# A change to a kernel

A Trainium2 kernel in raw Bass for eight cores. Each change is traced through the code before it is run; then its result is given, and at the end why.

## The inputs

From the reference program:

~~~python
D_MODEL = 1024
BATCH = 4
SEQ = 4096
DEPTH = 1
N_Q_HEADS = 8
N_KV_HEADS = 2
HEAD_DIM = 64
ATTN_WIDTH = N_Q_HEADS * HEAD_DIM
KV_WIDTH = N_KV_HEADS * HEAD_DIM
WINDOW = 128
BLOCK = 128
ROPE_DIM = HEAD_DIM // 4
ROPE_THETA = 500000.0
SSM_WIDTH = D_MODEL // 2
SSM_GROUP = 16
N_SSM_GROUPS = SSM_WIDTH // SSM_GROUP
SSM_STATE = 64
N_DIRS = 2
DT_MIN = 1e-3
DT_MAX = 1e-1
MIX_WIDTH = ATTN_WIDTH + SSM_WIDTH
IN_WIDTH = ATTN_WIDTH + 2 * KV_WIDTH + SSM_WIDTH
D_FF = 2816
CONV_WIDTH = 3
EPS = 1e-6
F32 = jnp.float32
def setup_inputs(seed: int = 0) -> dict:
    key = jax.random.key(seed)
    ks = jax.random.split(key, 24)
    G, P, C = N_SSM_GROUPS, SSM_STATE, SSM_GROUP
    nrm = lambda k, shape: jax.random.normal(k, shape, dtype=F32)
    x = nrm(ks[0], (BATCH, SEQ, D_MODEL))
    norm_mix_g = 1.0 + 0.02 * nrm(ks[1], (DEPTH, D_MODEL))
    w_in = nrm(ks[2], (DEPTH, D_MODEL, IN_WIDTH)) * D_MODEL ** -0.5
    n_idx = jnp.arange(P, dtype=F32)
    a_re = -0.5 + 0.01 * nrm(ks[3], (DEPTH, N_DIRS, G, P))
    a_im = math.pi * n_idx + 0.01 * nrm(ks[4], (DEPTH, N_DIRS, G, P))
    log_step = jax.random.uniform(ks[5], (DEPTH, N_DIRS, G), dtype=F32,
                                  minval=math.log(DT_MIN), maxval=math.log(DT_MAX))
    b_re = nrm(ks[6], (DEPTH, N_DIRS, G, P, C)) * (2.0 * C) ** -0.5
    b_im = nrm(ks[7], (DEPTH, N_DIRS, G, P, C)) * (2.0 * C) ** -0.5
    c_re = nrm(ks[8], (DEPTH, N_DIRS, G, C, P)) * P ** -0.5
    c_im = nrm(ks[9], (DEPTH, N_DIRS, G, C, P)) * P ** -0.5
    d_skip = 0.5 * nrm(ks[10], (DEPTH, G, C))
    w_glu = nrm(ks[11], (DEPTH, SSM_WIDTH, SSM_WIDTH)) * SSM_WIDTH ** -0.5
    sink = 0.5 * nrm(ks[12], (DEPTH, N_Q_HEADS))
    norm_attn_g = 1.0 + 0.02 * nrm(ks[13], (DEPTH, ATTN_WIDTH))
    norm_ssm_g = 1.0 + 0.02 * nrm(ks[14], (DEPTH, SSM_WIDTH))
    w_out = nrm(ks[15], (DEPTH, MIX_WIDTH, D_MODEL)) * MIX_WIDTH ** -0.5
    norm_ffn_g = 1.0 + 0.02 * nrm(ks[16], (DEPTH, D_MODEL))
    w_up = nrm(ks[17], (DEPTH, D_MODEL, 2 * D_FF)) * D_MODEL ** -0.5
    conv_w = nrm(ks[18], (DEPTH, CONV_WIDTH, 2 * D_FF)) * CONV_WIDTH ** -0.5
    conv_b = 0.02 * nrm(ks[19], (DEPTH, 2 * D_FF))
    w_down = nrm(ks[20], (DEPTH, D_FF, D_MODEL)) * D_FF ** -0.5
    norm_final_g = 1.0 + 0.02 * nrm(ks[21], (D_MODEL,))
    return {"x": x, "norm_mix_g": norm_mix_g, "w_in": w_in, "a_re": a_re, "a_im": a_im,
            "log_step": log_step, "b_re": b_re, "b_im": b_im, "c_re": c_re, "c_im": c_im,
            "d_skip": d_skip, "w_glu": w_glu, "sink": sink, "norm_attn_g": norm_attn_g,
            "norm_ssm_g": norm_ssm_g, "w_out": w_out, "norm_ffn_g": norm_ffn_g, "w_up": w_up,
            "conv_w": conv_w, "conv_b": conv_b, "w_down": w_down, "norm_final_g": norm_final_g}
~~~

## The kernel

This version passes the check below. Parts that the changes do not touch are left out, as marked.

~~~python
import contextlib
import numpy as np
import concourse.bass as bass
import concourse.mybir as mybir
from concourse.bass_utils import run_bass_kernel_spmd
F32 = mybir.dt.float32
BF16 = mybir.dt.bfloat16
I32 = mybir.dt.int32
ALU = mybir.AluOpType
AF = mybir.ActivationFunctionType
ADD, SUB, MUL, MIN, MAX = ALU.add, ALU.subtract, ALU.mult, ALU.min, ALU.max
D = 1024
# ... lines 13 to 21 left out
TWO_PI = float(2.0 * np.pi)
PI = float(np.pi)
# ... lines 24 to 39 left out
class Area:
    def __init__(self, nc, lo_kb, hi_kb):
        self.nc, self.cur = nc, SB_BASE + int(lo_kb * 1024)
        self.hi = min(SB_END, SB_BASE + int(hi_kb * 1024))
    def alloc(self, name, shape, dt):
        nbytes = int(np.prod(shape[1:])) * (2 if dt == BF16 else 4)
        nbytes = (nbytes + 63) // 64 * 64
        assert self.cur + nbytes <= self.hi, (name, shape, self.cur, nbytes, self.hi)
        t = self.nc.alloc_sbuf_tensor_at(name, list(shape), dt, offset=self.cur)
        self.cur += nbytes
        return t
    def pair(self, name, shape, dt, n=2):
        return [self.alloc(f"{name}{i}", shape, dt) for i in range(n)]
# ... lines 53 to 59 left out
        before, self.emptied[i] = self.emptied[i], emptied_by
# ... lines 61 to 63 left out
def build_once(known):
# ... lines 65 to 69 left out
    pos_d = din("pos", [1, 513])
    win_d = din("w_in", [D, 1280])
    gains_d = din("gains", [1, 3584])
    gcol_d = din("gcol", [128, 12])
    are_d = din("are", [128, 32])
    aim_d = din("aim", [128, 32])
    ls_d = din("ls", [128, 32])
# ... lines 77 to 82 left out
    sink_d = din("sink", [1, 8])
    wout_d = din("w_out", [D, D])
    wup_d = din("w_up", [D, 2 * DFF])
    cw_d = din("cw", [128, 3 * 44])
    cb_d = din("cb", [128, 44])
    wdn_d = din("w_down", [DFF, D])
    ident_d = din("ident", [128, 128])
    rmat_d = din("rmat", [128, 128])
    ifr_d = din("ifr", [128, 1])
    msk_d = din("msk", [128, 256])
    sidx_d = din("sidx", [1, 256])
# ... lines 94 to 101 left out
    def semaphore(name):
        return stack.enter_context(nc.semaphore(name))
    pe_done, dve_done, act_done, pool_done = (semaphore(n) for n in ("pe_done", "dve_done", "act_done", "pool_done"))
# ... lines 105 to 107 left out
    def dve_up(*key):
        return ev.note("dve", key)
# ... lines 110 to 115 left out
    def dve_at(*key):
        return ev.at("dve", key)
    def act_at(*key):
        return ev.at("act", key)
# ... lines 120 to 122 left out
    ident_f = fixed.alloc("ident_f", [128, 128], F32)
    ident = fixed.alloc("ident", [128, 128], BF16)
    rmat_f = fixed.alloc("rmat_f", [128, 128], F32)
    rmat = fixed.alloc("rmat", [128, 128], BF16)
    msk_f = fixed.alloc("msk_f", [128, 256], F32)
    msk = fixed.alloc("msk", [128, 256], BF16)
    ifr = fixed.alloc("ifr", [128, 1], F32)
    esink = fixed.alloc("esink", [128, 8], F32)
    cw = fixed.alloc("cw", [128, 132], F32)
    cb = fixed.alloc("cb", [128, 44], F32)
    epsc = fixed.alloc("epsc", [128, 1], F32)
    onec = fixed.alloc("onec", [128, 1], F32)
    step = fixed.alloc("step", [128, 4], F32)
    gcol = fixed.alloc("gcol", [128, 12], F32)
    nst = fixed.alloc("nst", [128, 3, 32], F32)
    stat = fixed.alloc("stat", [128, 128], F32)
    bbar = Area(nc, 5.5, 9.5).alloc("bbar", [128, 2, 512], F32)
    g_fin = Area(nc, 5.5, 9.5).alloc("g_fin", [128, D], F32)
    ncraw = Area(nc, 9.5, 13.5).alloc("ncraw", [128, 2, 512], F32)
    wglu_bf = Area(nc, 9.5, 13.5).alloc("wglu_bf", [128, 4, 512], BF16)
    braw = Area(nc, 13.5, 17.5).alloc("braw", [128, 2, 512], F32)
# ... lines 144 to 147 left out
    prm_area = Area(nc, 196.25, 207.8)
    prm = prm_area.alloc("prm", [128, 21, 32], F32)
    (P_ARE, P_AIM, P_DT, P_ER, P_TH, P_C, P_S, P_LR, P_LI, P_T0, P_T1, P_T2, P_CR, P_CI, P_R16, P_T3,
     P_T4, P_T5, P_T6, P_T7, P_F16) = range(21)
    pri = prm_area.alloc("pri", [128, 32], I32)
    PW = prm_area.alloc("PW", [128, 2, 32, 17], F32)
    sidx = prm_area.alloc("sidx", [128, 256], F32)
    Cbf = prm_area.alloc("Cbf", [128, 2, 32, 16], BF16)
    def P(i):
# ... lines 157 to 163 stand in the diff
    cosT = pj.pair("cosT", [128, 512], F32)
    sinT = pj.pair("sinT", [128, 512], F32)
    rta = pj.alloc("rta", [128, 512], F32)
    rtb = pj.alloc("rtb", [128, 512], F32)
    qst = pj.pair("qst", [128, 4, 512], BF16)
    kst = pj.pair("kst", [128, 512], BF16)
    vst = [Area(nc, lo, lo + 2).alloc(f"vst{i}", [128, 4, 130], BF16) for i, lo in enumerate((17.5, 51.5))]
    ma = Area(nc, 19.5, 51.5)
    Mc = ma.pair("Mc", [128, 2, 4, 2, 16, 16], BF16, 4)
# ... lines 173 to 180 left out
    ang = sc.alloc("ang", [128, 4, 256], F32)
# ... lines 182 to 184 left out
    angb = an_area.alloc("angb", [128, 513], F32)
    angi = an_area.alloc("angi", [128, 513], I32)
    angs = an_area.pair("angs", [128, 513], F32)
    mm = Area(nc, 180.25, 196.25).pair("mm", [128, 4, 256], F32, 4)
# ... lines 189 to 220 left out
    TW = 410
# ... lines 222 to 229 left out
    x2 = fd.pair("x2", [128, D], F32)
    yo = fd.pair("yo", [128, D], F32)
# ... lines 232 to 235 left out
    pst = Banks([wide[:, i, :] for i in (4, 5)])
    ps_s = Banks([wide[:, 2 * i:2 * i + 2, :] for i in range(2)])
    psq = Banks([wide[:, i, :] for i in (4, 5)])
# ... lines 239 to 244 stand in the diff
    Yg_out = [semaphore(f"Yg_out{i}") for i in range(NYG)]
    ys_in = semaphore("ys_in")
    w_late = semaphore("w_late")
# ... lines 248 to 254 stand in the diff
    k_out = [semaphore(f"k_out{i}") for i in range(2)]
    v_out = [semaphore(f"v_out{i}") for i in range(2)]
    qkv_in = semaphore("qkv_in")
    xc_in = [semaphore(f"xc_in{i}") for i in range(3)]
    wst_late = semaphore("wst_late")
    g_late = semaphore("g_late")
    x1_out = [semaphore(f"x1_out{i}") for i in range(3)]
    wub_in = [semaphore(f"wub_in{i}") for i in range(4)]
    wdn_in = semaphore("wdn_in")
    wdn_late = semaphore("wdn_late")
    x1r_in = [semaphore(f"x1r_in{i}") for i in range(2)]
    y_out = [semaphore(f"y_out{i}") for i in range(2)]
# ... lines 267 to 271 left out
    def tensor_program(pe):
# ... lines 273 to 290 left out
        def rotated(g, c):
            nn = qkv_tiles(g) * 128
            rows = 128 if c == 0 else 32
            src = qst[g % 2][:, 0, 0:nn] if c == 0 else kst[g % 2][:, 0:nn]
            pr = place["r", g, c] = f_bank("dve", "rtb", g, c)
            pe.wait_ge(act_done, act_at("q", g, c))
            pe.matmul(pr[0:rows, 0:nn], rmat[:, 0:rows], src, start=True, stop=True).then_inc(pe_done, pe_up("r", g, c))
        for j in range(4):
            turned_tile(0, j)
        for g in range(8):
            hT = hTs[g % 2]
            nn = qkv_tiles(g) * 128 if g < NQKV_G else 0
            if g:
                pe.wait_ge(act_done, act_at("hT", g, 0 if g <= NQKV_G else 2))
                pe.wait_ge(dve_done, dve_at("hT", g, 1 if g <= NQKV_G else 3))
            if nn:
                for c in (0, 4):
                    pf = place["q", g, c] = f_bank("dve", "rta", g, c)
                    for k in range(8):
                        if g == 0 and c == 0:
                            if k == 0:
                                pe.wait_ge(act_done, act_at("hT", 0, 2))
# ... lines 313 to 355 left out
        def turned_weights(c):
            M = Mc[c]
            for d in range(2):
                pe.wait_ge(dve_done, dve_at("M", c, d))
                for hf in range(2):
                    pb = place["wb", c, d, hf] = b_bank("act", "wb", c, d, hf)
                    for i in range(8):
                        q, ri, sub = 2 * hf + i // 4, i // 2 % 2, i % 2
# ... lines 364 to 427 left out
        def outputs(c):
            pe.wait_ge(dve_done, dve_at("P", c, 1))
            pe.wait_ge(act_done, act_at("T0", c, 1))
            U, T, W = Ub[c % 2], Tt[c % 2], Wc[c]
# ... lines 432 to 563 left out
        pe.wait_ge(act_done, act_at("h2T", 16))
        pe.wait_ge(pool_done, pool_at("h2T0"))
        for p in range(NPAIR):
            for t in range(NT):
                t0 = t * TW
# ... lines 569 to 585 left out
                    ins = pe.matmul(pf[:], actT[:, p, n * 128:(n + 1) * 128], wdn[p][:, hf * 512:(hf + 1) * 512],
                                    start=(p == 0), stop=(p == NPAIR - 1))
                ins.then_inc(pe_done, pe_up("dn", n, hf))
# ... lines 589 to 599 stand in the diff
            v.wait_ge(dve_done, ev.count["dve"])
        def tt(out, a, b, op, *key):
            v.tensor_tensor(out=out, in0=a, in1=b, op=op).then_inc(dve_done, dve_up(*key))
        def ts(out, a, s1, s2, op0, op1, *key):
# ... lines 604 to 707 stand in the diff
            ap = PW[:, ri, 16 * d + 4 * c:16 * d + 4 * c + 4, lo:lo + 16]
            return qkc(ap if up else ap[:, :, ::-1], 3)
        def coeff(t, ri, d, c):
            at = 256 * d + 64 * c
            return qkc(t[:, ri, at:at + 64].rearrange("p (q c) -> p q c", c=16), 2)
        mk = [m[:].rearrange("p q (k c) -> p q k c", c=16) for m in mm]
        def to_states(c, d, ri):
            lr, li = power(0, d, c, 0, d == 1), power(1, d, c, 0, d == 1)
            br, bi = coeff(bbar, ri, d, c), coeff(bbar, 1 - ri, d, c)
            ta, tb = mk[2 * ri], mk[2 * ri + 1]
            settled()
            tt(ta, lr, br, MUL, "M_a", c, d, ri)
            tt(tb, li, bi, MUL, "M_b", c, d, ri)
            after("M_b", c, d, ri)
            tt(Mc[c][:, d, :, ri, :, :], ta, tb, ADD if ri else SUB, *(("M", c, d) if ri else ("M_r", c, d)))
        def from_states(c):
            for d in range(2):
# ... lines 725 to 727 left out
                lr, li = power(0, d, c, 1, d == 0), power(1, d, c, 1, d == 0)
# ... lines 729 to 738 left out
        def norm_group(g):
            gs = slice(4 * g, 4 * g + 4)
            v.wait_ge(act_done, act_at("rms", g))
            v.reciprocal(out=nst[:, 2, gs], in_=nst[:, 1, gs]).then_inc(dve_done, dve_up("rstd", g))
# ... lines 743 to 747 left out
        def odd_transposed(g, j):
# ... lines 749 to 751 left out
            v.tensor_copy(out=hTs[g % 2][:, :, j * 128:(j + 1) * 128],
                          in_=place["tr", g, j][:].rearrange("p (k t) -> p k t", k=8)).then_inc(dve_done, dve_up("hT", g, j))
# ... lines 754 to 762 left out
        def rotated(g, c):
            n, rows = qkv_tiles(g) * 128, slice(0, 128 if c == 0 else 32)
            out = qst[g % 2][rows, 0, 0:n] if c == 0 else kst[g % 2][rows, 0:n]
            v.wait_ge(act_done, act_at("q", g, c))
            if c == 0:
                after("sinT", g)
# ... lines 769 to 772 left out
            tt(rta[rows, 0:n], place["q", g, c][rows, 0:n], cosT[g % 2][rows, 0:n], MUL, "rta", g, c)
            v.wait_ge(pe_done, pe_at("r", g, c))
# ... lines 775 to 815 stand in the diff
            if d == 0:
                br, bi = bu_ps[0][:, :, 0:n], bu_ps[1][:, :, 0:n]
            else:
                br, bi = bu_ps[0][:, :, ::-1], bu_ps[1][:, :, ::-1]
            m = [t[:, :, 0:n] for t in mm]
            v.wait_ge(act_done, act_at("tab", c, d))
            v.wait_ge(pe_done, pe_at("bu", c, d, 0))
            settled()
            tt(m[0], br, cs[:], MUL, "mm", c, d, 0)
# ... lines 825 to 832 left out
            for ri in range(2):
                after("wr" if ri == 0 else "wi", c, d)
                for q in range(4):
                    rho = prm[:, P_R16, 16 * d + 4 * c + q:16 * d + 4 * c + q + 1].to_broadcast([128, n])
                    v.tensor_tensor_scan(out=mm[2 * ri + 1][:, q, 0:n], data0=rho, data1=mm[2 * ri][:, q, 0:n], initial=0.0,
                                         op0=MUL, op1=ADD).then_inc(dve_done, dve_up("z", c, d, ri, q))
# ... lines 839 to 857 left out
        v.wait_ge(act_done, act_at("u", 7, 3))
        v.memset(Pr[0][:, :, :, 0:1], 0.0).then_inc(dve_done, dve_up("Pr0"))
        v.memset(skips[:], 0.0).then_inc(dve_done, dve_up("skips0"))
        v.memset(Ew[:], 0.0).then_inc(dve_done, dve_up("Ew0"))
        after("Ew0")
        v.tensor_copy(out=Ew[:, 112:240], in_=ident[:]).then_inc(dve_done, dve_up("Ew"))
        v.wait_ge(b_in, 96)
        for e in range(2):
            rows = slice(64 * e, 64 * e + 16)
# ... lines 867 to 872 stand in the diff
            if c < 3:
                from_states(c + 1)
        def masked(n):
            for kb in (n - 1, n + 1):
                if kb >= 0:
                    m = msk[:, 0:128] if kb == n - 1 else msk[:, 128:256]
                    pt = PT[n % 2][kb - n + 1][:].rearrange("p g (j t) -> p (g j) t", j=4)
                    v.wait_ge(act_done, act_at("p", n, kb))
                    tt(pt, pt, m.unsqueeze(1).to_broadcast([128, 8, 128]), MUL, "p", n, kb)
        def attended(n):
            h = n % 2
            for g in range(2):
# ... lines 885 to 889 left out
                v.reciprocal(out=rd, in_=rd).then_inc(dve_done, dve_up("rden", n, g))
# ... lines 891 to 896 left out
            v.scalar_tensor_tensor(out=mixed[h][:], in0=attn[h][:], scalar=1.0, in1=attn[h][:], op0=MUL, op1=MUL,
                                   accum_out=bst[:, B_SQA, n:n + 1]).then_inc(dve_done, dve_up("sqa", n))
        def attn_mixed(n):
            h = n % 2
            v.wait_ge(act_done, act_at("rsa", n))
            stt(mixed[h][:], attn[h][:], bst[:, B_RSA, n:n + 1], g_att[:], MUL, MUL, "mixa", n)
        def gated(t):
            w = min(64, NO - 64 * t)
            for co in range(4):
                v.wait_ge(act_done, act_at("sig", t, co))
# ... lines 907 to 909 left out
        def residual(n):
# ... lines 911 to 915 left out
            for hf in range(2):
                v.wait_ge(pe_done, pe_at("x1", n, hf))
                cols = slice(hf * 512, (hf + 1) * 512)
                stt(x1[i][:, cols], place["x1", n, hf][:], bst[:, B_RS, n:n + 1], xc[i][:, cols], MUL, ADD, "x1", n, hf)
        def normed_residual(n):
            v.wait_ge(act_done, act_at("rsf", n))
# ... lines 922 to 928 stand in the diff
            gated(t)
            if t == 1:
                v.wait_ge(wst_late, 16)
                for k in range(4):
                    ts(wout_bf[:, 4 + k, :], wst_ssm[:, k, :], gcol[:, k:k + 1], None, MUL, ALU.bypass, "wout", k)
# ... lines 934 to 944 left out
        for p in range(NPAIR):
            for t in range(NT):
                n = min(TW, T_OWN - t * TW)
                i = (p * NT + t) % NC
                for gv in range(2):
                    ch = gv * NPAIR + p
                    c, pf = cv[i][gv], place["up", p, t, gv]
                    v.wait_ge(act_done, act_at("tap1", p, t, gv))
# ... lines 953 to 955 left out
        def sums(n):
            h = n % 2
            v.wait_ge(x1r_in[h], 16 * (n // 2 + 1))
            if n >= 2:
                v.wait_ge(act_done, act_at("sqo", n - 2))
# ... lines 961 to 966 left out
        def normed_sums(n):
            h = n % 2
            s = stat4(28 + n % 4)
            v.wait_ge(act_done, act_at("sqo", n))
            ts(s[:, 1:2], s[:, 0:1], 1.0 / D, EPS, MUL, ADD, "mso", n)
            v.wait_ge(act_done, act_at("rmso", n))
            v.reciprocal(out=s[:, 3:4], in_=s[:, 2:3]).then_inc(dve_done, dve_up("rstdo", n))
# ... lines 974 to 983 left out
    def scalar_program(a):
        def after(*key):
# ... lines 986 to 1003 stand in the diff
                if g:
                    a.wait_ge(pe_done, pe_at("tr", g - 1, j))
                act(hbs[j][:], xts[j][:], AF.Square, "sq", g, j, accum_out=nst[:, 0, 4 * g + j:4 * g + j + 1])
            after("sq", g, 3)
            act(nst[:, 1, 4 * g:4 * g + 4], nst[:, 0, 4 * g:4 * g + 4], AF.Sqrt, "rms", g, scale=1.0 / D, bias=epsc[:, 0:1])
        def even_transposed(g, j):
            a.wait_ge(pe_done, pe_at("tr", g, j))
            if g >= 2:
                a.wait_ge(pe_done, pe_at(*(("v", g - 2, qkv_tiles(g - 2) - 1) if g - 2 < NQKV_G else ("u", g - 2, 3))))
            act(hTs[g % 2][:, :, j * 128:(j + 1) * 128], place["tr", g, j][:].rearrange("p (k t) -> p k t", k=8), AF.Copy,
                "hT", g, j)
        def stored(g, c):
            nn = qkv_tiles(g) * 128
            if g >= 2 and c == 0:
                a.wait_ge(q_out[g % 2], 16 * (g // 2))
# ... lines 1019 to 1030 stand in the diff
                stored(g, 0)
                stored(g, 4)
            for c in range(4):
                a.wait_ge(pe_done, pe_at("u", g, c))
                act(uJ[:, c, :, g * 64:(g + 1) * 64], place["u", g, c][:].rearrange("p (n j) -> p j n", j=8), AF.Copy,
# ... lines 1036 to 1038 left out
            if g < NQKV_G:
# ... lines 1040 to 1048 left out
                for j in range(qkv_tiles(g)):
                    a.wait_ge(pe_done, pe_at("v", g, j))
                    act(vst[g % 2][:, j, :].rearrange("p (g d) -> p g d", g=2)[:, :, 0:64],
                        place["v", g, j][:, 0:128].rearrange("p (g d) -> p g d", g=2), AF.Copy, "v", g, j)
            if g < 6:
                squares(g + 2)
        def turns(c, d):
# ... lines 1056 to 1061 stand in the diff
            after("turns_a", c, d, 3)
            act(angn[:, :, 0:n], ang[:, :, 0:n], AF.Copy, "turns_i", c, d)
            after("turns_i", c, d)
            act(angf[:, :, 0:n], angn[:, :, 0:n], AF.Copy, "turns", c, d)
# ... lines 1066 to 1076 left out
        def to_states(c, d):
            if c:
                a.wait_ge(pe_done, pe_at("bu", c - 1, d, 1))
            for hf in range(2):
                a.wait_ge(pe_done, pe_at("wb", c, d, hf))
                act(WB[d][:, 2 * hf:2 * hf + 2, :, :, :].rearrange("p q r s x -> p (q r s x)"), place["wb", c, d, hf][:], AF.Copy,
                    "wb", c, d, hf)
        def within(c):
# ... lines 1085 to 1092 left out
            T = Tt[c % 2]
# ... lines 1094 to 1107 left out
        a.wait_ge(dve_done, dve_at("ncraw"))
# ... lines 1109 to 1140 left out
        def power_of(out, in_, key, n, scale, bias=None):
# ... lines 1142 to 1213 left out
        for p in range(NPAIR):
            for t in range(NT):
# ... lines 1216 to 1219 left out
                for gv in range(2):
                    ch = gv * NPAIR + p
                    a.wait_ge(pe_done, pe_at("up", p, t, gv))
                    act(cv[k % NC][gv][:, 0:n], place["up", p, t, gv][:, 1:n + 1], AF.Identity, "tap1", p, t, gv,
                        scale=cw[:, 44 + ch:45 + ch], bias=cb[:, ch:ch + 1])
# ... lines 1225 to 1227 left out
        for n in range(16):
# ... lines 1229 to 1231 left out
            if n:
                after("sqo", n - 1)
            act(jk[:], x2[h][:], AF.Square, "sqo", n, accum_out=s[:, 0:1])
# ... lines 1235 to 1240 stand in the diff
            n, sp = qkv_tiles(gr), gr % 2
            cols = slice(gr * 512, gr * 512 + n * 128)
            g.wait_ge(dve_done, dve_at("rot", gr, 4))
            if gr == 0:
                g.wait_ge(pool_done, pool_at("vst", 1))
            g.wait_ge(act_done, act_at("v", gr, n - 1))
# ... lines 1247 to 1249 left out
            g.dma_start(out=vs_d[:, gr * 4:gr * 4 + n, :], in_=vst[sp][:, 0:n, :]).then_inc(v_out[sp], 16)
# ... lines 1251 to 1255 left out
        def fraction(c, d):
            n = NC16 if d == 0 else 256
            g.wait_ge(act_done, act_at("turns", c, d))
            g.tensor_tensor(out=ang[:, :, 0:n], in0=ang[:, :, 0:n], in1=angf[:, :, 0:n], op=SUB).then_inc(
# ... lines 1260 to 1272 left out
        g.wait_ge(act_done, act_at("Cbf", 1))
# ... lines 1274 to 1294 left out
        g.wait_ge(act_done, act_at("rsf", 16))
# ... lines 1296 to 1298 left out
        for p in range(NPAIR):
            for t in range(NT):
# ... lines 1301 to 1308 left out
                g.wait_ge(act_done, act_at("silu", p, t))
                g.wait_ge(dve_done, dve_at("tap2", p, t, 1))
                g.tensor_tensor(out=actT[:, p, t * TW:t * TW + n], in0=cv[k % NC][0][:, 0:n], in1=cv[k % NC][1][:, 0:n],
                                op=MUL).then_inc(pool_done, pool_up("actT", p, t))
        g.wait_ge(pe_done, pe_at("up", NPAIR - 1, NT - 1, 1))
# ... lines 1314 to 1328 stand in the diff
                if gr:
                    s.wait_ge(dve_done, dve_at("hb", gr - 1, j))
# ... lines 1331 to 1347 stand in the diff
            for c in range(4):
                s.dma_start(out=us_d[c * 128:(c + 1) * 128, :, 64 * g0:64 * g1], in_=uJ[:, c, :, 64 * g0:64 * g1]).then_inc(
                    u_out, 16)
# ... lines 1351 to 1360 left out
        for e in range(2):
            s.dma_start(out=dskc[64 * e:64 * e + 16, :], in_=dsk_d[:, :]).then_inc(b_in, 16)
# ... lines 1363 to 1371 left out
        for c in range(4):
            if c == 1:
                s.wait_ge(dve_done, dve_at("bbar"))
                s.dma_start(out=g_ffn[:], in_=gains_d[:, G_FFN:G_FFN + D].partition_broadcast(128)).then_inc(gains_in, 16)
                s.dma_start(out=g_att[:], in_=gains_d[:, G_ATT:G_ATT + 512].partition_broadcast(128)).then_inc(gains_in, 16)
            if c == 3:
# ... lines 1378 to 1387 left out
                s.dma_start(out=g_fin[:], in_=gains_d[:, G_FIN:G_FIN + D].partition_broadcast(128)).then_inc(g_late, 16)
            for g in range(8):
                s.wait_ge(act_done, act_at("gelu", c, g))
# ... lines 1391 to 1400 left out
        s.wait_ge(act_done, act_at("gelu", 3, 7))
# ... lines 1402 to 1431 left out
def _consts():
# ... lines 1433 to 1439 left out
    ifr = np.zeros((128, 1), np.float32)
    base = np.power(np.float32(500000.0), -np.arange(8, dtype=np.float32) / np.float32(8.0)).astype(np.float32)
    for r in range(128):
        ifr[r, 0] = base[r % 8] / np.float32(TWO_PI)
    kk = np.arange(128)[:, None]
    qq = np.arange(128)[None, :]
    msk = np.concatenate([(kk >= qq), (kk <= qq)], axis=1).astype(np.float32)
    return ident, rmat, ifr, msk
_NC_CACHE = {}
def _prep_inputs(inp, dbg=False):
    f = lambda a: np.ascontiguousarray(np.asarray(a, dtype=np.float32))
    x = f(inp["x"])
    w_in = f(inp["w_in"][0])
# ... lines 1453 to 1457 left out
    ident, rmat, ifr, msk = _consts()
# ... lines 1459 to 1463 left out
    shared = dict(
        w_in=w_in_r, gains=np.ascontiguousarray(gains),
        gcol=np.ascontiguousarray(np.concatenate([f(inp["norm_ssm_g"][0]).reshape(4, 128),
# ... lines 1467 to 1469 left out
        cb=np.ascontiguousarray(f(inp["conv_b"][0]).reshape(44, 128).T),
        w_down=f(inp["w_down"][0]), ident=ident, rmat=rmat, ifr=ifr, msk=msk,
        sidx=np.arange(256, dtype=np.float32)[None, :])
# ... lines 1473 to 1479 left out
    for h in range(2):
# ... lines 1481 to 1483 left out
        per_half.append(dict(
            are=ep(a_re[sl]), aim=ep(a_im[sl]), ls=ep(lst[sl]),
            bre=ep_b(b_re[sl]), bim=ep_b(b_im[sl]), cre=ep_c(c_re[sl]), cim=ep_c(c_im[sl]),
            cw=np.ascontiguousarray(cwh.reshape(3, 44, 128).transpose(2, 0, 1).reshape(128, 132)),
# ... lines 1488 to 1512 left out
~~~

## The check

Each version is built for the chip and then run in the instruction-level simulator with its race detector on. The run must end, and the outputs must be finite and agree with the reference within bounds. A version can fail by a data race, a semaphore race, a deadlock, NaN or inf, wrong values, a read of memory that it has not written, or a refusal by the build. The simulator fills memory that was never written with NaN and refuses most reads of bytes that still belong to an earlier tile. The race detector takes semaphore waits and drains, with what follows from them, as order. Queue order serves between TensorE's matmuls and transposes, except in the row-tile case below; on another engine it does not order a compute instruction's write after an earlier compute instruction's read, whatever the distance. It also counts as data races, when nothing orders them, two engines on one PSUM bank and 32-partition quadrant, reads included; two matmuls from different row tiles of one tiling mode into one bank and quadrant; and two Pool instructions in which different Q7 cores both read or both write the same 16 partitions, the cores being counted from each operand's start partition. A wait on an engine's compute instruction covers its earlier compute instructions. Most reads of SBUF or PSUM bytes last written under another tensor's name are refused, padding included.

## Change 1, to the kernel above

~~~diff
--- before.py
+++ after.py
@@ -157,7 +157,8 @@
         return prm[:, i, :]
     pj = Area(nc, 87.5, 180.25)
     w_in_bf = pj.alloc("w_in_bf", [128, 8, 1280], BF16)
-    wst = pj.pair("wst", [128, 1280], F32) + Area(nc, 180.25, 190.25).pair("wst_", [128, 1280], F32)
+    wst = (pj.pair("wst", [128, 1280], F32) + Area(nc, 180.25, 190.25).pair("wst_", [128, 1280], F32)
+           + Area(nc, 55.5, 75.5).pair("wstu", [128, 1280], F32, 4))
     xts = pj.pair("xt", [128, D], F32, 4)
     hbs = pj.pair("hb", [128, D], BF16, 4)
     hTs = pj.pair("hT", [128, 8, 512], BF16)
@@ -239,6 +240,8 @@
     psb = Banks([nc.alloc_psum_tensor(f"psb{i}", [128, 1024], BF16) for i in range(2)])
     place = {}
     const_in = semaphore("const_in")
+    late_in = semaphore("late_in")
+    log_in = semaphore("log_in")
     mask_in = semaphore("mask_in")
     u_out = semaphore("u_out")
     U_in = [semaphore(f"U_in{i}") for i in range(2)]
@@ -248,7 +251,7 @@
     gains_in = semaphore("gains_in")
     param_in = semaphore("param_in")
     b_in = semaphore("b_in")
-    wst_in = [semaphore(f"wst_in{i}") for i in range(4)]
+    wst_in = [semaphore(f"wst_in{i}") for i in range(8)]
     pos_in = semaphore("pos_in")
     xt_in = [semaphore(f"xt_in{i}") for i in range(4)]
     q_out = [semaphore(f"q_out{i}") for i in range(2)]
@@ -589,11 +592,9 @@
     def vector_program(v):
         v.memset(epsc[:], EPS).then_inc(dve_done, dve_up("epsc"))
         v.memset(onec[:], 1.0).then_inc(dve_done, dve_up("onec"))
-        v.wait_ge(const_in, 16 * 7)
+        v.wait_ge(const_in, 16 * 3)
         v.tensor_copy(out=ident[:], in_=ident_f[:]).then_inc(dve_done, dve_up("ident"))
         v.tensor_copy(out=rmat[:], in_=rmat_f[:]).then_inc(dve_done, dve_up("rmat"))
-        v.wait_ge(mask_in, 16)
-        v.tensor_copy(out=msk[:], in_=msk_f[:]).then_inc(dve_done, dve_up("msk"))
         def after(*key):
             v.wait_ge(dve_done, dve_at(*key))
         def settled():
@@ -604,104 +605,6 @@
             v.tensor_scalar(out=out, in0=a, scalar1=s1, scalar2=s2, op0=op0, op1=op1).then_inc(dve_done, dve_up(*key))
         def stt(out, a, s, b, op0, op1, *key):
             v.scalar_tensor_tensor(out=out, in0=a, scalar=s, in1=b, op0=op0, op1=op1).then_inc(dve_done, dve_up(*key))
-        v.wait_ge(pos_in, 16)
-        ts(angb[:], angb[:], ifr[:, 0:1], None, MUL, ALU.bypass, "an")
-        after("an")
-        v.tensor_copy(out=angi[:], in_=angb[:]).then_inc(dve_done, dve_up("an_i"))
-        after("an_i")
-        tt(angb[:], angb[:], angi[:], SUB, "an_r")
-        v.wait_ge(act_done, act_at("dt"))
-        settled()
-        tt(P(P_T0), P(P_ARE), P(P_DT), MUL, "are_dt")
-        settled()
-        tt(P(P_TH), P(P_AIM), P(P_DT), MUL, "th")
-        settled()
-        ts(P(P_T1), P(P_TH), 1.0 / TWO_PI, None, MUL, ALU.bypass, "turns")
-        settled()
-        v.tensor_copy(out=pri[:], in_=P(P_T1)).then_inc(dve_done, dve_up("turns_i"))
-        settled()
-        v.tensor_copy(out=P(P_T2), in_=pri[:]).then_inc(dve_done, dve_up("turns_f"))
-        settled()
-        stt(P(P_T1), P(P_T2), -TWO_PI, P(P_TH), MUL, ADD, "ang")
-        settled()
-        ts(P(P_T1), P(P_T1), PI, -PI, MIN, MAX, "ang2")
-        settled()
-        tt(P(P_T4), P(P_ARE), P(P_ARE), MUL, "are2")
-        settled()
-        tt(P(P_T5), P(P_AIM), P(P_AIM), MUL, "aim2")
-        settled()
-        tt(P(P_T4), P(P_T4), P(P_T5), ADD, "lam2")
-        settled()
-        v.reciprocal(out=P(P_T3), in_=P(P_T4)).then_inc(dve_done, dve_up("rlam2"))
-        settled()
-        ts(P(P_T4), P(P_TH), 16.0 / TWO_PI, None, MUL, ALU.bypass, "f16")
-        settled()
-        v.tensor_copy(out=pri[:], in_=P(P_T4)).then_inc(dve_done, dve_up("f16_i"))
-        settled()
-        v.tensor_copy(out=P(P_T5), in_=pri[:]).then_inc(dve_done, dve_up("f16_f"))
-        settled()
-        tt(P(P_F16), P(P_T4), P(P_T5), SUB, "F16")
-        v.wait_ge(act_done, act_at("an_h"))
-        tt(angs[1][:], angs[1][:], angs[1][:], MUL, "an_h2")
-        after("an_h2")
-        ts(cosT[0][:], angs[1][:, 0:512], -2.0, 1.0, MUL, ADD, "cosT", 0)
-        ts(step[:, 1:2], angs[1][:, 512:513], -2.0, 1.0, MUL, ADD, "step_c")
-        v.tensor_copy(out=step[:, 0:1], in_=angs[0][:, 512:513]).then_inc(dve_done, dve_up("step_s"))
-        ts(step[:, 2:3], angs[0][:, 512:513], -1.0, None, MUL, ALU.bypass, "step_n")
-        v.tensor_copy(out=sinT[0][:], in_=angs[0][:, 0:512]).then_inc(dve_done, dve_up("sinT", 0))
-        v.wait_ge(act_done, act_at("half_sin"))
-        settled()
-        tt(P(P_T2), P(P_T2), P(P_T2), MUL, "half_sin2")
-        settled()
-        ts(P(P_C), P(P_T2), -2.0, 1.0, MUL, ADD, "cos")
-        settled()
-        tt(P(P_LR), P(P_ER), P(P_C), MUL, "lr")
-        settled()
-        tt(P(P_LI), P(P_ER), P(P_S), MUL, "li")
-        settled()
-        tt(P(P_T4), P(P_ER), P(P_ER), MUL, "r2")
-        settled()
-        tt(P(P_T4), P(P_T4), P(P_T4), MUL, "r4")
-        settled()
-        tt(P(P_T4), P(P_T4), P(P_T4), MUL, "r8")
-        settled()
-        tt(P(P_R16), P(P_T4), P(P_T4), MUL, "r16")
-        settled()
-        ts(P(P_T0), P(P_LR), -1.0, None, ADD, ALU.bypass, "lr1")
-        settled()
-        tt(P(P_T1), P(P_T0), P(P_ARE), MUL, "c1")
-        settled()
-        tt(P(P_T2), P(P_LI), P(P_AIM), MUL, "c2")
-        settled()
-        tt(P(P_T1), P(P_T1), P(P_T2), ADD, "c3")
-        settled()
-        tt(P(P_CR), P(P_T1), P(P_T3), MUL, "cr")
-        settled()
-        tt(P(P_T1), P(P_LI), P(P_ARE), MUL, "c4")
-        settled()
-        tt(P(P_T2), P(P_T0), P(P_AIM), MUL, "c5")
-        settled()
-        tt(P(P_T1), P(P_T1), P(P_T2), SUB, "c6")
-        settled()
-        tt(P(P_CI), P(P_T1), P(P_T3), MUL, "ci")
-        settled()
-        v.memset(PW[:, 0, :, 0:1], 1.0).then_inc(dve_done, dve_up("pw00"))
-        v.memset(PW[:, 1, :, 0:1], 0.0).then_inc(dve_done, dve_up("pw01"))
-        v.tensor_copy(out=PW[:, 0, :, 1], in_=P(P_LR)).then_inc(dve_done, dve_up("pw10"))
-        v.tensor_copy(out=PW[:, 1, :, 1], in_=P(P_LI)).then_inc(dve_done, dve_up("pw", 1))
-        pwt = [hTs[1][:, k, :].bitcast(F32) for k in range(4)]
-        for k in (1, 2, 4, 8):
-            ar, ai = PW[:, 0, :, 1:k + 1], PW[:, 1, :, 1:k + 1]
-            br, bi = (PW[:, ri, :, k:k + 1].to_broadcast([128, 32, k]) for ri in range(2))
-            s0, s1, s2, s3 = (t[:, 0:32 * k].rearrange("p (q k) -> p q k", k=k) for t in pwt)
-            settled()
-            tt(s0, ar, br, MUL, "pw_a", k)
-            tt(s1, ai, bi, MUL, "pw_b", k)
-            tt(s2, ar, bi, MUL, "pw_c", k)
-            tt(s3, ai, br, MUL, "pw_d", k)
-            settled()
-            tt(PW[:, 0, :, k + 1:2 * k + 1], s0, s1, SUB, "pw_r", k)
-            tt(PW[:, 1, :, k + 1:2 * k + 1], s2, s3, ADD, "pw", 2 * k)
         def qkc(ap, ax):
             return ap.unsqueeze(ax).to_broadcast([128, 4, 16, 16])
         def power(ri, d, c, lo, up):
@@ -775,41 +678,158 @@
             tt(rtb[rows, 0:n], place["r", g, c][rows, 0:n], sinT[g % 2][rows, 0:n], MUL, "rtb", g, c)
             after("rtb", g, c)
             tt(out, rta[rows, 0:n], rtb[rows, 0:n], ADD, "rot", g, c)
+        def positions():
+            v.wait_ge(pos_in, 32)
+            ts(angb[:], angb[:], ifr[:, 0:1], None, MUL, ALU.bypass, "an")
+            after("an")
+            v.tensor_copy(out=angi[:], in_=angb[:]).then_inc(dve_done, dve_up("an_i"))
+            after("an_i")
+            tt(angb[:], angb[:], angi[:], SUB, "an_r")
+        def rates():
+            v.wait_ge(param_in, 32)
+            v.wait_ge(act_done, act_at("dt"))
+            settled()
+            tt(P(P_T0), P(P_ARE), P(P_DT), MUL, "are_dt")
+            settled()
+            tt(P(P_TH), P(P_AIM), P(P_DT), MUL, "th")
+            settled()
+            ts(P(P_T1), P(P_TH), 1.0 / TWO_PI, None, MUL, ALU.bypass, "turns")
+            settled()
+            v.tensor_copy(out=pri[:], in_=P(P_T1)).then_inc(dve_done, dve_up("turns_i"))
+            settled()
+            v.tensor_copy(out=P(P_T2), in_=pri[:]).then_inc(dve_done, dve_up("turns_f"))
+            settled()
+            stt(P(P_T1), P(P_T2), -TWO_PI, P(P_TH), MUL, ADD, "ang")
+            settled()
+            ts(P(P_T1), P(P_T1), PI, -PI, MIN, MAX, "ang2")
+            settled()
+            tt(P(P_T4), P(P_ARE), P(P_ARE), MUL, "are2")
+            settled()
+            tt(P(P_T5), P(P_AIM), P(P_AIM), MUL, "aim2")
+            settled()
+            tt(P(P_T4), P(P_T4), P(P_T5), ADD, "lam2")
+            settled()
+            v.reciprocal(out=P(P_T3), in_=P(P_T4)).then_inc(dve_done, dve_up("rlam2"))
+            settled()
+            ts(P(P_T4), P(P_TH), 16.0 / TWO_PI, None, MUL, ALU.bypass, "f16")
+            settled()
+            v.tensor_copy(out=pri[:], in_=P(P_T4)).then_inc(dve_done, dve_up("f16_i"))
+            settled()
+            v.tensor_copy(out=P(P_T5), in_=pri[:]).then_inc(dve_done, dve_up("f16_f"))
+            settled()
+            tt(P(P_F16), P(P_T4), P(P_T5), SUB, "F16")
+        def first_tables():
+            v.wait_ge(act_done, act_at("an_h"))
+            tt(angs[1][:], angs[1][:], angs[1][:], MUL, "an_h2")
+            after("an_h2")
+            ts(cosT[0][:], angs[1][:, 0:512], -2.0, 1.0, MUL, ADD, "cosT", 0)
+            ts(step[:, 1:2], angs[1][:, 512:513], -2.0, 1.0, MUL, ADD, "step_c")
+            v.tensor_copy(out=step[:, 0:1], in_=angs[0][:, 512:513]).then_inc(dve_done, dve_up("step_s"))
+            ts(step[:, 2:3], angs[0][:, 512:513], -1.0, None, MUL, ALU.bypass, "step_n")
+            v.tensor_copy(out=sinT[0][:], in_=angs[0][:, 0:512]).then_inc(dve_done, dve_up("sinT", 0))
+        def transition():
+            v.wait_ge(act_done, act_at("half_sin"))
+            settled()
+            tt(P(P_T2), P(P_T2), P(P_T2), MUL, "half_sin2")
+            settled()
+            ts(P(P_C), P(P_T2), -2.0, 1.0, MUL, ADD, "cos")
+            settled()
+            tt(P(P_LR), P(P_ER), P(P_C), MUL, "lr")
+            settled()
+            tt(P(P_LI), P(P_ER), P(P_S), MUL, "li")
+            settled()
+            tt(P(P_T4), P(P_ER), P(P_ER), MUL, "r2")
+            settled()
+            tt(P(P_T4), P(P_T4), P(P_T4), MUL, "r4")
+            settled()
+            tt(P(P_T4), P(P_T4), P(P_T4), MUL, "r8")
+            settled()
+            tt(P(P_R16), P(P_T4), P(P_T4), MUL, "r16")
+            settled()
+            ts(P(P_T0), P(P_LR), -1.0, None, ADD, ALU.bypass, "lr1")
+            settled()
+            tt(P(P_T1), P(P_T0), P(P_ARE), MUL, "c1")
+            settled()
+            tt(P(P_T2), P(P_LI), P(P_AIM), MUL, "c2")
+            settled()
+            tt(P(P_T1), P(P_T1), P(P_T2), ADD, "c3")
+            settled()
+            tt(P(P_CR), P(P_T1), P(P_T3), MUL, "cr")
+            settled()
+            tt(P(P_T1), P(P_LI), P(P_ARE), MUL, "c4")
+            settled()
+            tt(P(P_T2), P(P_T0), P(P_AIM), MUL, "c5")
+            settled()
+            tt(P(P_T1), P(P_T1), P(P_T2), SUB, "c6")
+            settled()
+            tt(P(P_CI), P(P_T1), P(P_T3), MUL, "ci")
+            settled()
+        def powers():
+            v.memset(PW[:, 0, :, 0:1], 1.0).then_inc(dve_done, dve_up("pw00"))
+            v.memset(PW[:, 1, :, 0:1], 0.0).then_inc(dve_done, dve_up("pw01"))
+            v.tensor_copy(out=PW[:, 0, :, 1], in_=P(P_LR)).then_inc(dve_done, dve_up("pw10"))
+            v.tensor_copy(out=PW[:, 1, :, 1], in_=P(P_LI)).then_inc(dve_done, dve_up("pw", 1))
+            pwt = [t[:, h:h + 256] for t in (rta, rtb) for h in (0, 256)]
+            for k in (1, 2, 4, 8):
+                ar, ai = PW[:, 0, :, 1:k + 1], PW[:, 1, :, 1:k + 1]
+                br, bi = (PW[:, ri, :, k:k + 1].to_broadcast([128, 32, k]) for ri in range(2))
+                s0, s1, s2, s3 = (t[:, 0:32 * k].rearrange("p (q k) -> p q k", k=k) for t in pwt)
+                settled()
+                tt(s0, ar, br, MUL, "pw_a", k)
+                tt(s1, ai, bi, MUL, "pw_b", k)
+                tt(s2, ar, bi, MUL, "pw_c", k)
+                tt(s3, ai, br, MUL, "pw_d", k)
+                settled()
+                tt(PW[:, 0, :, k + 1:2 * k + 1], s0, s1, SUB, "pw_r", k)
+                tt(PW[:, 1, :, k + 1:2 * k + 1], s2, s3, ADD, "pw", 2 * k)
+        def scaled_inputs():
+            v.wait_ge(b_in, 64)
+            ts(ncraw[:], ncraw[:], -1.0, None, MUL, ALU.bypass, "ncraw")
+            def v3(ap):
+                return ap.rearrange("p (a c) -> p a c", c=16)
+            def bc(ap):
+                return ap.unsqueeze(2).to_broadcast([128, 32, 16])
+            t0, t1, t2, t3 = (v3(m[:].rearrange("p q n -> p (q n)")[:, 0:512]) for m in mm)
+            tt(t0, v3(braw[:, 0, :]), bc(P(P_CR)), MUL, "bb_a")
+            tt(t1, v3(braw[:, 1, :]), bc(P(P_CI)), MUL, "bb_b")
+            tt(t2, v3(braw[:, 1, :]), bc(P(P_CR)), MUL, "bb_c")
+            tt(t3, v3(braw[:, 0, :]), bc(P(P_CI)), MUL, "bb_d")
+            after("bb_d")
+            tt(v3(bbar[:, 0, :]), t0, t1, SUB, "bb_r")
+            tt(v3(bbar[:, 1, :]), t2, t3, ADD, "bbar")
+        def weights_scaled(kc):
+            v.wait_ge(wst_in[kc], 16)
+            ts(w_in_bf[:, kc, :], wst[kc][:], gcol[:, 4 + kc:5 + kc], None, MUL, ALU.bypass, "w_in", kc)
         norm_group(0)
         odd_transposed(0, 1)
+        weights_scaled(1)
         odd_transposed(0, 3)
-        for kc in (1, 3, 5, 7):
-            v.wait_ge(wst_in[kc % 4], 16 * (kc // 4 + 1))
-            ts(w_in_bf[:, kc, :], wst[kc % 4][:], gcol[:, 4 + kc:5 + kc], None, MUL, ALU.bypass, "w_in", kc)
-        v.wait_ge(b_in, 64)
-        v.wait_ge(act_done, act_at("w_in", 6))
-        after("w_in", 7)
-        ts(ncraw[:], ncraw[:], -1.0, None, MUL, ALU.bypass, "ncraw")
-        def v3(ap):
-            return ap.rearrange("p (a c) -> p a c", c=16)
-        def bc(ap):
-            return ap.unsqueeze(2).to_broadcast([128, 32, 16])
-        t0, t1, t2, t3 = (v3(m[:].rearrange("p q n -> p (q n)")[:, 0:512]) for m in mm)
-        tt(t0, v3(braw[:, 0, :]), bc(P(P_CR)), MUL, "bb_a")
-        tt(t1, v3(braw[:, 1, :]), bc(P(P_CI)), MUL, "bb_b")
-        tt(t2, v3(braw[:, 1, :]), bc(P(P_CR)), MUL, "bb_c")
-        tt(t3, v3(braw[:, 0, :]), bc(P(P_CI)), MUL, "bb_d")
-        after("bb_d")
-        tt(v3(bbar[:, 0, :]), t0, t1, SUB, "bb_r")
-        tt(v3(bbar[:, 1, :]), t2, t3, ADD, "bbar")
+        weights_scaled(3)
+        positions()
+        weights_scaled(5)
+        rates()
+        weights_scaled(7)
+        first_tables()
         for g in range(8):
             if g < 7:
                 norm_group(g + 1)
             if g < NQKV_G:
                 rotated(g, 0)
                 rotated(g, 4)
-            to_states(g // 2, g % 2, 0)
+            if g == 0:
+                transition()
+            else:
+                to_states((g - 1) // 2, (g - 1) % 2, 0)
             if g < 7:
                 for j in (3, 1) if g < NQKV_G else (1, 3):
                     odd_transposed(g + 1, j)
             if g + 1 < NQKV_G:
                 next_tables(g)
-            to_states(g // 2, g % 2, 1)
+            if g == 0:
+                powers()
+                scaled_inputs()
+            else:
+                to_states((g - 1) // 2, (g - 1) % 2, 1)
         def chunk_scan(c, d):
             n = NC16 if d == 0 else 256
             cs, sn = cosC[d], sinC[d]
@@ -867,6 +887,8 @@
             tt(skips[rows, :, :], ident_f[rows, rows].unsqueeze(1).to_broadcast([16, 32, 16]),
                dskc[rows, :].unsqueeze(2).to_broadcast([16, 32, 16]), MUL, *(("skips",) if e else ("skips", 0)))
         from_states(0)
+        for ri in range(2):
+            to_states(3, 1, ri)
         for c in range(4):
             chunk_scan(c, 0)
             chunk_scan(c, 1)
@@ -922,7 +944,10 @@
             if n >= 2:
                 v.wait_ge(pe_done, pe_at("h2", n - 2))
             stt(h2b[n % 2][:], x1[n % 3][:], bst[:, B_RSF, n:n + 1], g_ffn[:], MUL, MUL, "h2b", n)
+        v.wait_ge(mask_in, 16)
+        v.tensor_copy(out=msk[:], in_=msk_f[:]).then_inc(dve_done, dve_up("msk"))
         v.wait_ge(gains_in, 32)
+        after("msk")
         masked(0)
         v.wait_ge(ys_in, 16 * 32)
         for t in range(5):
@@ -986,18 +1011,11 @@
             a.wait_ge(act_done, act_at(*key))
         def act(out, in_, func, *key, **how):
             a.activation(out=out, in_=in_, func=func, **how).then_inc(act_done, act_up(*key))
-        a.wait_ge(const_in, 16 * 7)
-        act(esink[:], esink[:], AF.Exp, "esink")
-        a.wait_ge(param_in, 16 * 4)
-        act(P(P_DT), P(P_DT), AF.Exp, "dt")
-        a.wait_ge(dve_done, dve_at("are_dt"))
-        act(P(P_ER), P(P_T0), AF.Exp, "er")
-        a.wait_ge(dve_done, dve_at("an_r"))
-        act(angs[0][:], angb[:], AF.Sin, "an_s", scale=6.283185)
-        act(angs[1][:], angb[:], AF.Sin, "an_h", scale=3.141592)
-        a.wait_ge(dve_done, dve_at("ang2"))
-        act(P(P_S), P(P_T1), AF.Sin, "sin")
-        act(P(P_T2), P(P_T1), AF.Sin, "half_sin", scale=0.5)
+        for out, src in ((ident_f, ident_d), (gcol, gcol_d), (rmat_f, rmat_d)):
+            a.dma_start(out=out[:], in_=src[:, :]).then_inc(const_in, 16)
+        a.dma_start(out=P(P_DT), in_=ls_d[:, :]).then_inc(log_in, 16)
+        a.dma_start(out=P(P_ARE), in_=are_d[:, :]).then_inc(param_in, 16)
+        a.dma_start(out=P(P_AIM), in_=aim_d[:, :]).then_inc(param_in, 16)
         def squares(g):
             for j in range(4):
                 a.wait_ge(xt_in[j], 16 * (g + 1))
@@ -1019,12 +1037,29 @@
                 a.wait_ge(k_out[g % 2], 16 * (g // 2))
             a.wait_ge(pe_done, pe_at("q", g, c))
             act(qst[g % 2][:, c, 0:nn] if c < 4 else kst[g % 2][:, 0:nn], place["q", g, c][:, 0:nn], AF.Copy, "q", g, c)
+        def weights_scaled(kc):
+            a.wait_ge(const_in, 16 * 3)
+            a.wait_ge(wst_in[kc], 16)
+            act(w_in_bf[:, kc, :], wst[kc][:], AF.Copy, "w_in", kc, scale=gcol[:, 4 + kc:5 + kc])
         squares(0)
         even_transposed(0, 0)
+        weights_scaled(0)
         even_transposed(0, 2)
-        for kc in (0, 2, 4, 6):
-            a.wait_ge(wst_in[kc % 4], 16 * (kc // 4 + 1))
-            act(w_in_bf[:, kc, :], wst[kc % 4][:], AF.Copy, "w_in", kc, scale=gcol[:, 4 + kc:5 + kc])
+        weights_scaled(2)
+        a.wait_ge(late_in, 16 * 3)
+        act(esink[:], esink[:], AF.Exp, "esink")
+        a.wait_ge(log_in, 16)
+        act(P(P_DT), P(P_DT), AF.Exp, "dt")
+        a.wait_ge(dve_done, dve_at("are_dt"))
+        act(P(P_ER), P(P_T0), AF.Exp, "er")
+        weights_scaled(4)
+        a.wait_ge(dve_done, dve_at("an_r"))
+        act(angs[0][:], angb[:], AF.Sin, "an_s", scale=6.283185)
+        act(angs[1][:], angb[:], AF.Sin, "an_h", scale=3.141592)
+        weights_scaled(6)
+        a.wait_ge(dve_done, dve_at("ang2"))
+        act(P(P_S), P(P_T1), AF.Sin, "sin")
+        act(P(P_T2), P(P_T1), AF.Sin, "half_sin", scale=0.5)
         squares(1)
         for g in range(8):
             if g < NQKV_G:
@@ -1056,6 +1091,8 @@
             n = NC16 if d == 0 else 256
             if c or d:
                 after("tab_h", *((c, 0) if d else (c - 1, 1)))
+            else:
+                a.wait_ge(late_in, 16 * 4)
             for q in range(4):
                 at = 16 * d + 4 * c + q
                 act(ang[:, q, 0:n], sidx[:, 0:n], AF.Copy, "turns_a", c, d, q, scale=prm[:, P_F16, at:at + 1])
@@ -1235,6 +1272,13 @@
             a.wait_ge(dve_done, dve_at("mso", n))
             act(s[:, 2:3], s[:, 1:2], AF.Sqrt, "rmso", n)
     def gpsimd_program(g):
+        g.dma_start(out=ifr[:], in_=ifr_d[:, :]).then_inc(pos_in, 16)
+        g.dma_start(out=angb[:], in_=pos_d.partition_broadcast(128)).then_inc(pos_in, 16)
+        g.dma_start(out=esink[:], in_=sink_d.partition_broadcast(128)).then_inc(late_in, 16)
+        g.dma_start(out=cw[:], in_=cw_d[:, :]).then_inc(late_in, 16)
+        g.dma_start(out=cb[:], in_=cb_d[:, :]).then_inc(late_in, 16)
+        g.dma_start(out=sidx[:], in_=sidx_d.partition_broadcast(128)).then_inc(late_in, 16)
+        g.dma_start(out=msk_f[:], in_=msk_d[:, :]).then_inc(mask_in, 16)
         for i in range(2):
             g.memset(vst[i][:], 1.0).then_inc(pool_done, pool_up("vst", i))
         for gr in range(NQKV_G):
@@ -1314,15 +1358,6 @@
         for p in range(NPRE, NPAIR):
             load_down(p, wdn_late)
     def sync_program(s):
-        s.dma_start(out=angb[:], in_=pos_d.partition_broadcast(128)).then_inc(pos_in, 16)
-        for out, src in ((ident_f, ident_d), (rmat_f, rmat_d), (ifr, ifr_d), (cw, cw_d), (cb, cb_d), (gcol, gcol_d)):
-            s.dma_start(out=out[:], in_=src[:, :]).then_inc(const_in, 16)
-        s.dma_start(out=esink[:], in_=sink_d.partition_broadcast(128)).then_inc(const_in, 16)
-        s.dma_start(out=msk_f[:], in_=msk_d[:, :]).then_inc(mask_in, 16)
-        s.dma_start(out=P(P_ARE), in_=are_d[:, :]).then_inc(param_in, 16)
-        s.dma_start(out=P(P_AIM), in_=aim_d[:, :]).then_inc(param_in, 16)
-        s.dma_start(out=P(P_DT), in_=ls_d[:, :]).then_inc(param_in, 16)
-        s.dma_start(out=sidx[:], in_=sidx_d.partition_broadcast(128)).then_inc(param_in, 16)
         def load_x(gr):
             for j in range(4):
                 t = gr * 4 + j
@@ -1331,17 +1366,13 @@
                 s.dma_start(out=xts[j][:], in_=x_d[t * 128:(t + 1) * 128, :]).then_inc(xt_in[j], 16)
         load_x(0)
         for kc in range(8):
-            if kc >= 4:
-                if kc % 2:
-                    s.wait_ge(dve_done, dve_at("w_in", kc - 4))
-                else:
-                    s.wait_ge(act_done, act_at("w_in", kc - 4))
-            s.dma_start(out=wst[kc % 4][:], in_=win_d[kc * 128:(kc + 1) * 128, :]).then_inc(wst_in[kc % 4], 16)
+            s.dma_start(out=wst[kc][:], in_=win_d[kc * 128:(kc + 1) * 128, :]).then_inc(wst_in[kc], 16)
+        load_x(1)
         s.dma_start(out=braw[:, 0, :], in_=bre_d[:, :]).then_inc(b_in, 16)
         s.dma_start(out=braw[:, 1, :], in_=bim_d[:, :]).then_inc(b_in, 16)
         s.dma_start(out=ncraw[:, 0, :], in_=cre_d[:, :]).then_inc(b_in, 16)
         s.dma_start(out=ncraw[:, 1, :], in_=cim_d[:, :]).then_inc(b_in, 16)
-        for gr in range(1, 8):
+        for gr in range(2, 8):
             load_x(gr)
         def store_u(g0, g1):
             s.wait_ge(act_done, act_at("u", g1 - 1, 3))
~~~

### Trace

1. The hunks, in order.
 - `wst` gains four 5120-byte slots, `wstu`, at 55.5–75.5 KiB.
 - New semaphores are `late_in` and `log_in`, and `wst_in` grows to eight.
 - The DVE `const_in` wait falls from 7 to 3 DMAs, and the `msk` copy leaves the start.
 - The parameter chain becomes `positions`, `rates`, `first_tables`, `transition`, `powers` and `scaled_inputs`, run later. `pwt` moves from `hTs[1]` to `rta`/`rtb`.
 - DVE `to_states` shifts by one group, with (3,1) after `from_states(0)`. `msk` is copied before `masked(0)`.
 - ACT drops its opening waits, issues six DMAs, and moves `esink`, `dt`, `er` and the sines after `squares(0)`.
 - `turns(0,0)` gains a `late_in` wait of 64.
 - Pool issues seven DMAs. SP loses the constants and the `wst` reuse waits, and issues `load_x(1)` earlier.

2. `wstu`: 4 × 1280 × 4 = 20480 bytes, exactly 20 KiB, so the Area assertion holds. Which tensor otherwise owns 55.5–75.5 KiB is in left-out lines and cannot be checked. Each kc now has its own slot and its own semaphore, waited at 16. The dropped SP waits protected slot reuse, and no slot is reused, so their loss is harmless.

3. `wst[2]` and `wst[3]` lie at 180.25–190.25 KiB, under `mm`. Does `scaled_inputs` write `mm` too early, now that `act_at("w_in", 6)` and `after("w_in", 7)` are gone? At g=0 DVE first runs `rotated(0, 0)`, whose `v.wait_ge(act_done, act_at("q", g, c))` covers every earlier ACT compute instruction, `w_in` 2 included. DVE's own read for `w_in` 3 is covered by `settled()` in `transition` and `powers`. The bytes are safe.

4. `pwt` in `rta`/`rtb`: four 256-column views, and k=8 needs 32 × 8 = 256. The first product write follows `settled()`, so the reads of `rot` 0,4 have finished. `rotated(1, 0)` rewrites `rta` after `after("bb_d")`, which is later than the last `pw` sum on the same engine. That order is carried by a wait.

5. Is there a cycle between ACT and DVE? ACT: sq, rms, hT 0, w_in 0, hT 2, w_in 2, esink, dt, then it awaits `are_dt`. DVE: norm_group(0), hT 1, w_in 1, hT 3, w_in 3, positions, w_in 5, then `rates`, which awaits `dt`. `dt` precedes ACT's wait for `are_dt`, and `an_r` is in `positions`, before `rates`. ACT reaches `an_h` after w_in 4, and DVE awaits it only after w_in 7. `half_sin` comes before `squares(1)`, and `transition` waits after `norm_group(1)`. No cycle appears in the printed lines.

6. What did the removed ACT block order besides its own data? The old opening had `a.wait_ge(dve_done, dve_at("are_dt"))` ahead of `squares(0)`. A wait on a DVE instruction covers its earlier ones, so it also covered `v.memset(epsc[:], EPS)`, DVE's first instruction.
 - Reader: `act(nst[:, 1, 4 * g:4 * g + 4], ..., AF.Sqrt, "rms", g, scale=1.0 / D, bias=epsc[:, 0:1])`.
 - The new ACT order for g=0 is six `dma_start`s, then for j=0..3 `a.wait_ge(xt_in[j], 16)` and `sq`, then `after("sq", 0, 3)`, then `rms` 0.
 - `if g:` skips the PE wait at g=0.
 - `after` in the scalar program waits on `act_done`.

7. Could `xt_in` carry the order in from DVE? SP's `load_x(0)` is its first work now, and `if gr:` skips the DVE wait at gr=0. So `xt_in[0..3]` reach 16 with nothing from DVE behind them. `a.wait_ge(const_in, 16 * 3)` in `weights_scaled(0)` comes after `rms` 0, and its increments come from ACT's own DMAs. The first path from DVE into ACT is through PE's `tr` 0,0, which itself needs the normalised tile and so `rms` 0. ACT's read of `epsc` and DVE's write of it are therefore unordered. The Trainium skill's architecture page says engines run in parallel and synchronise only through semaphores. This is a data race on `epsc`. In time the memset probably lands long before, so NaN is unlikely, but the detector judges order.

8. `late_in`: Pool issues `esink`, `cw`, `cb` and `sidx` back to back, 16 each, 64 in all. ACT waits `a.wait_ge(late_in, 16 * 3)` before `act(esink[:], esink[:], AF.Exp, "esink")`. Can other increments meet 48? The Trainium skill's DMA page says a later DMA's early engine completions can fill the count of an earlier one sharing the semaphore. The `sidx` DMA is already in flight, so its increments can stand in for some of `esink`'s. This wait is ambiguous too: a semaphore race, with an unordered `esink` read behind it. It comes later on ACT than `rms` 0.

9. The other semaphores. `const_in` is 48 of 48, `pos_in` 32 of 32 (`ifr`, `angb`), `param_in` 32 of 32 (`P_ARE`, `P_AIM`), `log_in` 16 of 16 and `mask_in` 16 of 16. Each names its whole set. `positions` reads both `angb` and `ifr` after 32.

10. F16 for `turns`: `F16` is written in `rates`, before DVE's w_in 7. The PE waits for the weights are in left-out lines, so that path to ACT is not closed here. `msk` is copied after `mask_in` and `after("msk")` precedes `masked(0)`, its only printed user. `to_states(3, 1)` starts with `settled()`, so its `mm` writes follow those of `from_states(0)`.

11. Weighing: two faults stand. The `epsc` read in `rms` 0 has no semaphore path from the DVE memset on any schedule, and ACT meets it first. The `late_in` wait at 48 of 64 is met afterwards and would be a semaphore race. The forecast is a data race on `epsc`, with the semaphore race as the alternative report.

Verdict before the run: it fails with a data race (chance of passing: 4 in 100).

### Result

The version failed with a data race.

~~~text
RaceCondition: Single-core race (core 0)
READ(epsc_53) without proper synchronization with prior op WRITE(epsc_53) which is DVE instruction #1, but this READ is only synchronized with DVE instructions through #0.
Prior Instruction I-6941 : DVE Memset out=[dt.float32@epsc_53_set:[[1, 128], [1, 1]]] mode=Const constant=897988541  update:S[dve_done]++1
Current Instruction I-9408 : ACT Activation out=[dt.float32@nst_57_set+32:[[96, 128], [1, 4]]] in=[dt.float32@nst_57_set:[[96, 128], [1, 4]], dt.float32@epsc_53_set:[[1, 128], [1, 1]], 0.0009765625, 0] func=ActivationFunctionType.Sqrt  update:S[act_done]++1
  Fil
~~~

## Trying a fix

Steps 6 and 7 found this: DVE instruction #1 is the `epsc` memset, ACT's Sqrt is `rms` 0, synchronized only through #0. ACT needs a wait on `epsc` before `squares(0)`. Step 8's `late_in` wait of 48 among 64 unordered increments must become 64.

~~~diff
--- before.py
+++ after.py
@@ -1042,4 +1042,5 @@
             a.wait_ge(wst_in[kc], 16)
             act(w_in_bf[:, kc, :], wst[kc][:], AF.Copy, "w_in", kc, scale=gcol[:, 4 + kc:5 + kc])
+        a.wait_ge(dve_done, dve_at("epsc"))
         squares(0)
         even_transposed(0, 0)
@@ -1047,5 +1048,5 @@
         even_transposed(0, 2)
         weights_scaled(2)
-        a.wait_ge(late_in, 16 * 3)
+        a.wait_ge(late_in, 16 * 4)
         act(esink[:], esink[:], AF.Exp, "esink")
         a.wait_ge(log_in, 16)
~~~

The memset is DVE's first instruction and waits for nothing, so the new ACT wait cannot form a cycle and orders every later read of `epsc`. Pool issues all four `late_in` DMAs without a wait, so 64 is reachable and names the whole set. The risk left is a hidden overlap: the owner of 55.5 to 75.5 KiB and the place of `an_area` are in left-out lines, and both are now used at other times. A pass is more likely than not. Chance of passing: 76 in 100.

The patched version passed the check.

The pass confirms that the two edits together leave no race that the detector finds; the patched version was not run on a chip. The wait on `epsc` cures the reported fault. No run tested either edit alone. "ACT needs a wait on `epsc` before `squares(0)`" is too strict: before `rms` 0 is enough. That the `late_in` wait "must become 64" is too strict as well: a separate semaphore for `sidx` would let the wait for 48 stand, if the wait in `turns` were changed to match. What is given up: the first squares wait for the memset, and `esink` also waits for `sidx`, which it does not read.

## Why change 1 failed

The rule is the checker's: it takes semaphore waits and drains, with what follows from them, as order, and a wait on an engine's compute instruction covers its earlier compute instructions. Before the change ACT ran its waits for `are_dt`, `an_r` and `ang2` ahead of `squares(0)`, and each of them covered the first DVE memset.

The skill's architecture page calls unsynchronised access to one memory by parallel engines a real hazard, so a chip has no guarantee either. The memset would probably land first while ACT waits for `x`; not run.

The trace in hindsight. The forecast was right. Steps 6 and 7 decided it.

Step 3 is false in "At g=0 DVE first runs `rotated(0, 0)`": `norm_group(1)` runs first, and its wait for `rms` 1 already covers `w_in` 2 and `w_in` 6. The conclusion holds.

Step 8's second fault, 48 awaited of 64 on `late_in`, was not the one reported. The patched version does not have it: ACT waits for all 64 before `esink`, so the later wait for 64 in `turns` adds nothing.

Step 2's doubt about other owners of 55.5–75.5 KiB is settled for the checker by the pass. Step 7's `tr` 0,0 path and step 10's `mm` use in `from_states(0)` rested on left-out lines.

To carry over. When a start-up sequence is moved behind other work on an engine, list every earlier instruction that its semaphore waits covered, such as a constant's memset, and find a remaining wait for each reader. When DMAs share a semaphore, check that each increment that a wait does not count is ordered after the wait or after the increments that it counts.
